# A change to a kernel

A Trainium2 kernel in Tile for eight cores. Each change is traced through the code before it is run; then its result is given, and at the end why.

## The inputs

From the reference program:

~~~python
D_MODEL = 1024
BATCH = 1
SEQ = 1024
DEPTH = 1
PLE_DIM = 256
HG_WIDTH = D_MODEL // 2
HG_KDIM = 128
HG_HEADS = HG_WIDTH // HG_KDIM
HG_VDIM = HG_WIDTH // HG_HEADS
HG_CHUNK = 64
FOX_WIDTH = D_MODEL // 2
FOX_HDIM = 64
FOX_HEADS = FOX_WIDTH // FOX_HDIM
FOX_BLOCK = 128
D_FF = 4 * D_MODEL
N_IN = 4 * HG_WIDTH + 3 * FOX_WIDTH + FOX_HEADS + 2 * D_MODEL
LN_EPS = 1e-5
RMS_EPS = 1e-6
DEEPNORM_ALPHA = (2.0 * DEPTH) ** 0.25
DEEPNORM_BETA = (8.0 * DEPTH) ** -0.25
kernel_name = "hybrid_hgrn2_fox_deepnorm_block"
_drawn_inputs = setup_float32
def setup_float32(seed: int = 0) -> dict:
    key = jax.random.key(0)
    ks = jax.random.split(key, 20)
    f32 = jnp.float32
    nrm = lambda k, shape, s: jax.random.normal(k, shape, f32) * s
    beta = DEEPNORM_BETA
    return {
        "x": nrm(ks[0], (BATCH, SEQ, D_MODEL), 1.0),
        "p": nrm(ks[1], (DEPTH, BATCH, SEQ, PLE_DIM), 1.0),
        "ln0_g": 1.0 + nrm(ks[2], (D_MODEL,), 0.02),
        "ln0_b": nrm(ks[3], (D_MODEL,), 0.02),
        "w_in": nrm(ks[4], (DEPTH, D_MODEL, N_IN), D_MODEL ** -0.5),
        "hg_lb": nrm(ks[5], (DEPTH + 1, HG_WIDTH), 1.0),
        "hg_norm_g": 1.0 + nrm(ks[6], (DEPTH, HG_WIDTH), 0.02),
        "fox_fb": jnp.linspace(1.0, 4.0, FOX_HEADS, dtype=f32)[None, :] + nrm(ks[7], (DEPTH, FOX_HEADS), 0.1),
        "w_a": nrm(ks[8], (DEPTH, HG_WIDTH, D_MODEL), beta * HG_WIDTH ** -0.5),
        "w_b": nrm(ks[9], (DEPTH, FOX_WIDTH, D_MODEL), beta * FOX_WIDTH ** -0.5),
        "w_o": nrm(ks[10], (DEPTH, D_MODEL, D_MODEL), beta * D_MODEL ** -0.5),
        "ln1_g": 1.0 + nrm(ks[11], (DEPTH, D_MODEL), 0.02),
        "ln1_b": nrm(ks[12], (DEPTH, D_MODEL), 0.02),
        "w_ff1": nrm(ks[13], (DEPTH, D_MODEL, D_FF), beta * D_MODEL ** -0.5),
        "w_ff2": nrm(ks[14], (DEPTH, D_FF, D_MODEL), beta * D_FF ** -0.5),
        "w_pg": nrm(ks[15], (DEPTH, D_MODEL, D_MODEL), D_MODEL ** -0.5),
        "w_p": nrm(ks[16], (DEPTH, PLE_DIM, D_MODEL), beta * PLE_DIM ** -0.5),
        "ln2_g": 1.0 + nrm(ks[17], (DEPTH, D_MODEL), 0.02),
        "ln2_b": nrm(ks[18], (DEPTH, D_MODEL), 0.02),
    }
def setup_float32(seed=0):
    import zlib
    import numpy as np
    out = dict(_drawn_inputs(seed))
    spreads = {}
    factors = {'ln0_g': 2.819,
     'ln0_b': 2.917,
     'hg_lb': 6.58,
     'hg_norm_g': 30.343,
     'ln1_g': 7.846,
     'ln1_b': 8.111,
     'ln2_g': 23.703,
     'ln2_b': 23.957,
     'fox_fb': 2.685,
     'w_pg': 3.901}
    for name, (base, spread) in spreads.items():
        noise = np.random.default_rng([zlib.crc32(name.encode()), seed]).standard_normal(out[name].shape)
        drawn = base * np.exp(spread * noise) if base else spread * noise
        out[name] = __import__('jax').numpy.asarray(drawn.astype(out[name].dtype))
    for name, factor in factors.items():
        out[name] = (out[name] * factor).astype(out[name].dtype)
    return out
def setup_inputs():
    return {k: jnp.asarray(v).astype(jnp.bfloat16) for k, v in setup_float32(0).items()}
~~~

## The kernel

This version passes the check below. Parts that the changes do not touch are left out, as marked.

~~~python
import contextlib
import numpy as np
import ml_dtypes
import concourse.bass as bass
import concourse.tile as tile
from concourse import mybir
F32 = mybir.dt.float32
BF = mybir.dt.bfloat16
U8 = mybir.dt.uint8
ALU = mybir.AluOpType
AF = mybir.ActivationFunctionType
X = mybir.AxisListType.X
ALPHA = 2.0 ** 0.25
GROUPS = [list(range(8))]
CHIP = ("core_a", "core_b", "hbm")
def input_shard_spec():
    return {
        "x": (None, CHIP, None),
        "p": (None, None, CHIP, None),
        "fox_fb": (None, CHIP),
        "hg_lb": (None, ("core_b", "hbm")),
        "hg_norm_g": (None, ("core_b", "hbm")),
    }
# ... lines 24 to 37 left out
    mats.append(np.eye(128, dtype=bool))
    cb = np.stack(mats, 1).astype(np.float32)
# ... lines 40 to 44 left out
    cb = np.concatenate([cb, extra], 1).astype(ml_dtypes.bfloat16)
# ... lines 46 to 57 left out
def kernel(tc, ins, outs):
    nc = tc.nc
    pid = nc.partition_id()
    E = mybir.EngineType
    with tc.manual_schedule(engines={E.PE, E.Activation, E.DVE, E.SP}):
        _kernel(tc, ins, outs, pid)
def _kernel(tc, ins, outs, pid):
# ... lines 65 to 76 left out
    def after(a, b, how=None):
        tc.add_manual_dep(a.ins, b.ins.name, how or Sync, reason="order")
    with contextlib.ExitStack() as st:
        P1 = st.enter_context(tc.sbuf_pool(name="p1", bufs=1))
        WB = st.enter_context(tc.sbuf_pool(name="wb", bufs=12))
        PS = st.enter_context(tc.psum_pool(name="ps", bufs=1))
        sa = contextlib.ExitStack()
        PA = sa.enter_context(tc.sbuf_pool(name="pa", bufs=1))
        BUFS = {"d": 2, "s": 1, "f": 2, "acc": 2, "g": 1}
        def psum(tag, dtype=F32):
            return PS.tile([128, 512 if dtype == F32 else 1024], dtype, name=tag, tag=tag, bufs=BUFS[tag])
        def wtile(n):
            t = WB.tile([128, 4096], BF, name="w8k", tag="w8k")
            return t[:].rearrange("p (k c) -> p k c", k=n)
        queued = []
        def fetch(dst, src, depth=2):
            d = nc.sync.dma_start(out=dst, in_=src)
            if len(queued) >= depth:
                after(d, queued[-depth])
            queued.append(d)
        def load(ap, n, t=None, depth=2):
            v = wtile(n) if t is None else t[:].rearrange("p (k c) -> p k c", k=n)
            r = ap.rearrange("(k p) c -> p k c", p=128)
            for a in range(2):
                ks = slice(a * n // 2, (a + 1) * n // 2)
                fetch(v[:, ks, :], r[:, ks, :], depth)
            return v
        def exchange(o, i, stream, **kw):
            with tc.collective(replica_groups=GROUPS, shared_outs=[o], sems=1, stream=stream) as cc:
                (recv,) = cc.sems
                inc = cc.remote_dma_broadcast_einops(o, i, remote_sem=recv, **kw)
                trig = cc.last_trigger
                cc.wait_inc(recv, inc, acquire=[o])
            return trig
        ngate = [0]
        def pool_marker(trig):
            t = P1.tile([1, 1], F32, name="mark%d" % ngate[0])
            ngate[0] += 1
            m = nc.gpsimd.memset(t[:], 0.0)
            after(m, trig, NoSync)
            return m
        xt = P1.tile([128, 1024], BF, name="xt", tag="xt")
        nc.sync.dma_start(out=xt[:], in_=ins["x"][0])
        idt = P1.tile([128, 128], BF, name="idt")
        nc.sync.dma_start(out=idt[:], in_=id_d[:, :])
        ident = idt[:]
        vrow = P1.tile([35, 128], BF, name="vrow")
# ... lines 124 to 127 left out
        fb = PA.tile([128, 1], BF, name="fb")
        nc.sync.dma_start(out=fb[:], in_=ins["fox_fb"][0:1, 0:1].to_broadcast([128, 1]))
        lbrow = PA.tile([128, 2, 128], BF, name="lbrow")
        nc.sync.dma_start(out=lbrow[:], in_=ins["hg_lb"][:, :].unsqueeze(0).to_broadcast([128, 2, 128]))
        wfx = PA.tile([128, 8, 193], BF, name="wfx")
# ... lines 133 to 142 left out
        def load_hg(j):
            return nc.sync.dma_start(
                out=whg[:, :, j, :],
                in_=w_in[0, :, bass.ds(head * 128 + j * 512, 128)].rearrange("(k p) c -> p k c", p=128),
            )
        eps6 = P1.tile([128, 1], F32, name="eps6")
        nc.vector.memset(eps6[:], 1e-6)
        mhalf = P1.tile([128, 1], F32, name="mhalf")
        nc.vector.memset(mhalf[:], -0.5)
        warm = P1.tile([128, 1], F32, name="warm")
        nc.scalar.activation(warm[:], eps6[:], AF.Sigmoid)
        def ln_stats(srcs, tag):
            stt = P1.tile([128, len(srcs), 6], F32, name="lnst" + tag)
            for i, s in enumerate(srcs):
                nc.vector.bn_stats(stt[:, i, :], s)
            mv = P1.tile([128, 2], F32, name="lnmv" + tag)
            nc.vector.bn_aggr(mv[:], stt[:])
            r = P1.tile([128, 3], F32, name="lnr" + tag)
            nc.vector.tensor_scalar(r[:, 0:1], mv[:, 1:2], 1e-5, None, ALU.add)
            nc.gpsimd.tensor_tensor(r[:, 1:2], r[:, 0:1], mhalf[:], ALU.pow)
            nc.vector.scalar_tensor_tensor(r[:, 2:3], mv[:, 0:1], -1.0, r[:, 1:2], ALU.mult, ALU.mult)
            return r[:, 1:2], r[:, 2:3]
        vcol = P1.tile([128, 35], F32, name="vcol")
        def transpose_affine(src, g, b, dst):
            pst = [psum("f", BF), psum("f", BF)]
            for k in range(8):
                kk = k % 4
                nc.tensor.transpose(pst[k // 4][:, kk * 128 : (kk + 1) * 128], src[:, k * 128 : (k + 1) * 128], ident)
            for k in range(4):
                sl = slice(k * 128, (k + 1) * 128)
                nc.scalar.activation(dst[:, k, :], pst[0][:, sl], AF.Identity, scale=vcol[:, g + k : g + k + 1], bias=vcol[:, b + k : b + k + 1])
                nc.vector.tensor_scalar(dst[:, 4 + k, :], pst[1][:, sl], vcol[:, g + 4 + k : g + 5 + k], vcol[:, b + 4 + k : b + 5 + k], ALU.mult, ALU.add)
        psv0 = psum("d", BF)
        nc.tensor.transpose(psv0[:, 0:35], vrow[:], ident[0:35, 0:35])
        rstd, nmr = ln_stats([xt[:, 0:512], xt[:, 512:1024]], "0")
        xn = P1.tile([128, 1024], BF, name="xn", tag="xn")
        nc.vector.tensor_scalar(xn[:, 512:1024], xt[:, 512:1024], rstd, nmr, ALU.mult, ALU.add)
        nc.scalar.activation(xn[:, 0:512], xt[:, 0:512], AF.Identity, scale=rstd, bias=nmr)
        nc.vector.tensor_copy(vcol[:], psv0[:, 0:35])
        hown = P1.tile([128, 8, 128], BF, name="hown")
        transpose_affine(xn, 0, 8, hown)
        hall = P1.tile([128, 8, 8, 128], BF, name="hall", tag="hall")
# ... lines 185 to 191 left out
        after(load_hg(1), mk)
        load_hg(0)
        load_hg(3)
        cf = PA.tile([128, 2, 128], F32, name="cf")
        nc.sync.dma_start(out=cf[:], in_=cf_d[:, :].rearrange("p (m c) -> p m c", m=2))
        cb = P1.tile([128, 15, 128], BF, name="cb")
# ... lines 198 to 200 left out
        mu8 = PA.tile([128, 6, 128], U8, name="mu8")
        nc.sync.dma_start(out=mu8[:], in_=mu_d[:, :].rearrange("p (m c) -> p m c", m=6))
        gww = WB.tile([128, 4096], BF, name="w8k", tag="w8k")
        gw = gww[:, 0:2048].rearrange("p (k c) -> p k c", k=8)
        wp = gww[:, 2048:4096].rearrange("p (k c) -> p k c", k=2)
        nc.sync.dma_start(out=gw, in_=w_in[0, :, bass.ds(pid * 256 + 3592, 256)].rearrange("(k p) c -> p k c", p=128))
        pt = PA.tile([128, 256], BF, name="pt")
        nc.sync.dma_start(out=pt[:], in_=ins["p"][0, 0])
        nc.sync.dma_start(out=wp, in_=ins["w_p"][0].rearrange("(k p) c -> p k c", p=128))
        hhalf = wtile(4).rearrange("p r (k t) -> p r k t", k=8)
        wa = load(ins["w_a"][0], 4)
        wb64 = P1.tile([64, 8, 1024], BF, name="wb64")
        for a in range(2):
            fetch(wb64[:, 4 * a : 4 * a + 4, :], ins["w_b"][0].rearrange("(k p) c -> p k c", p=64)[:, 4 * a : 4 * a + 4, :])
        wo = [load(ins["w_o"][0, :, c * 512 : (c + 1) * 512], 8) for c in range(2)]
        wf1 = [load(ins["w_ff1"][0, :, c * 512 : (c + 1) * 512], 8) for c in range(6)]
        lbd = PA.tile([128, 2, 128], F32, name="lbd")
        nc.vector.tensor_tensor(lbd[:, 0, :], lbrow[:, 0, :], lbrow[:, 1, :], ALU.subtract)
        lbc = PA.tile([128, 3], F32, name="lbc")
# ... lines 220 to 226 left out
        fbf = PA.tile([128, 1], F32, name="fbf")
        nc.vector.tensor_copy(fbf[:], fb[:])
        qa = PA.tile([128, 1024], BF, name="qa")
        ka = PA.tile([128, 1024], BF, name="ka")
        nc.gpsimd.memset(qa[64:96, :], 0.0)
        nc.gpsimd.memset(ka[64:96, :], 0.0)
        nc.gpsimd.memset(qa[64:67, :], 1.0)
        nc.gpsimd.memset(qa[96:128, :], 0.0)
        nc.gpsimd.memset(ka[96:128, :], 0.0)
        nc.gpsimd.memset(ka[96:99, :], 1.0)
        va = PA.tile([128, 8, 128], BF, name="va")
        nc.gpsimd.memset(va[:], 1.0)
        fxl = PA.tile([128, 8], F32, name="fxl")
        stall = PA.tile([128, 9, 128], BF, name="stall")
        nc.gpsimd.memset(stall[:, 0, :], 0.0)
# ... lines 242 to 245 left out
        for g in range(2):
            ps = psum("f")
            for r in range(4):
                for k in range(8):
                    nc.tensor.matmul(ps[:, r * 65 : r * 65 + 65], hall[:, g * 4 + r, k, :], wfx[:, k, 128:193], start=(k == 0), stop=(k == 7))
            psv = ps[:, 0:260].rearrange("p (r c) -> p r c", r=4)
            nc.vector.tensor_copy(fxl[:, g * 4 : g * 4 + 4], psv[:, :, 64])
            nc.scalar.copy(va[:, g * 4 : g * 4 + 4, 0:64], psv[:, :, 0:64])
        ps = psum("d")
# ... lines 255 to 257 left out
        lf = PA.tile([128, 4, 128], F32, name="lf")
        lff = lf[:].rearrange("p c k -> p (c k)")
# ... lines 260 to 265 left out
        sgf = PA.tile([128, 512], F32, name="sgf", tag="sg32", bufs=2)
        nc.scalar.activation(sgf[:], psf[:], AF.Sigmoid)
        kT = PA.tile([128, 512], BF, name="kT")
# ... lines 269 to 272 left out
        sgq = PA.tile([128, 512], F32, name="sgq", tag="sg32", bufs=2)
        nc.scalar.activation(sgq[:], psq[:], AF.Sigmoid)
        qT = PA.tile([128, 512], BF, name="qT")
# ... lines 276 to 279 left out
        sgg = PA.tile([128, 512], F32, name="sgg", tag="sg32", bufs=2)
        nc.scalar.activation(sgg[:], psg[:], AF.Sigmoid)
        og = PA.tile([128, 512], F32, name="og")
        nc.vector.scalar_tensor_tensor(og[:], psg[:], hngf, sgg[:], ALU.mult, ALU.mult)
        lh = PA.tile([128, 4, 128], BF, name="lh")
        ll = PA.tile([128, 4, 128], BF, name="ll")
        fsm = PA.tile([128, 6, 8], F32, name="fsm")
        nc.vector.tensor_scalar(fsm[:, 0, :], fxl[:], fbf[:], None, ALU.add)
        nc.vector.scalar_tensor_tensor(fsm[:, 1, :], fsm[:, 0, :], -1.0, fsm[:, 0, :], ALU.mult, ALU.max)
        nc.vector.tensor_scalar(fsm[:, 0, :], fsm[:, 0, :], 0.0, None, ALU.min)
        nc.vector.memset(fsm[:, 3, 0:1], 0.0)
        nc.vector.memset(fsm[:, 4, :], 1.0)
        nc.scalar.preload_act_table_set("natural_log_exp_and_others")
        nc.scalar.activation(lff, lff, AF.Ln)
        nc.scalar.copy(lh[:].rearrange("p c k -> p (c k)"), lff)
        nc.vector.tensor_tensor(ll[:], lf[:], lh[:], ALU.subtract)
        nc.scalar.activation(fsm[:, 1, :], fsm[:, 1, :], AF.Exp, scale=-1.0)
        nc.scalar.activation(fsm[:, 1, :], fsm[:, 1, :], AF.Ln, bias=1.0)
        nc.vector.tensor_tensor(fsm[:, 2, :], fsm[:, 1, :], fsm[:, 0, :], ALU.subtract)
        nc.vector.tensor_tensor_scan(fsm[:, 3, 1:8], fsm[:, 4, 0:7], fsm[:, 2, 0:7], 0.0, ALU.mult, ALU.add)
        for c in range(2):
            ps = psum("f")
            for k in range(8):
                nc.tensor.matmul(ps[:], wfx[:, k, 0:128], hall[:, c * 4 : c * 4 + 4, k, :], start=(k == 0), stop=(k == 7))
            nc.vector.tensor_copy(ka[0:64, c * 512 : (c + 1) * 512], ps[64:128, :])
            nc.scalar.activation(qa[0:64, c * 512 : (c + 1) * 512], ps[0:64, :], AF.Copy, scale=0.125)
        c3 = PA.tile([128, 8, 3], BF, name="c3")
        cr = PA.tile([128, 8], F32, name="cr")
        def fox_c():
            psc = psum("g")
            nc.tensor.matmul(psc[:, 0:8], cf[:, 0, :], fsm[:, 2, :], start=True, stop=False)
            nc.tensor.matmul(psc[:, 0:8], cf[:, 1, :], fsm[:, 3, :], start=False, stop=True)
            nc.vector.tensor_copy(c3[:, :, 0], psc[:, 0:8])
            nc.vector.tensor_tensor(cr[:], psc[:, 0:8], c3[:, :, 0], ALU.subtract)
            nc.vector.tensor_copy(c3[:, :, 1], cr[:])
            nc.vector.tensor_tensor(c3[:, :, 2], cr[:], c3[:, :, 1], ALU.subtract)
        def fox_crow(c):
            ps = psum("f")
            for b in range(4):
                nc.tensor.matmul(ps[0:3, b * 128 : (b + 1) * 128], c3[:, c * 4 + b, :], ident, start=True, stop=True)
            nc.scalar.copy(ka[64:67, c * 512 : (c + 1) * 512], ps[0:3, :])
        def halves(t, h):
            return t[:].rearrange("p (b two h) -> p b two h", two=2, h=h)
        etile = {}
        def D(name, terms):
            ps = psum("d")
            for c in range(4):
                mm = [(m, s, src) for (m, s) in terms[c] for src in (lh, ll)]
                for n, (m, s, src) in enumerate(mm):
                    nc.tensor.matmul(ps[:, c * 128 : (c + 1) * 128], src[:, s, :], cb[:, m, :], start=(n == 0), stop=(n == len(mm) - 1))
            e = PA.tile([128, 512], BF, name="E", tag="E", bufs=3)
            nc.scalar.activation(e[:], ps[:], AF.Exp)
            etile[name] = e
        TERMS = {lev: [[(lev, c)] for c in range(4)] for lev in range(7)}
# ... lines 334 to 337 left out
        SEQ = ["suf"] + list(range(7)) + ["l128", "l256", "pre"]
        ks = PA.tile([128, 512], BF, name="ks")
        kst = PA.tile([128, 4, 128], BF, name="kst")
        stt = PA.tile([128, 128], BF, name="stt")
        sT = PA.tile([128, 4, 128], BF, name="sT")
        s128 = PA.tile([128, 2, 128], BF, name="s128")
        s256 = PA.tile([128, 2, 256], BF, name="s256")
        qp = PA.tile([128, 512], BF, name="qp")
        hsel = PA.tile([128, 128], BF, name="hsel")
        vv = PA.tile([128, 4, 128], BF, name="vv")
        wt = {}
        def proj_v():
            psv = psum("g")
            for c in range(4):
                for k in range(8):
                    nc.tensor.matmul(psv[:, c * 128 : (c + 1) * 128], hhalf[:, c, k, :], whg[:, k, 2, :], start=(k == 0), stop=(k == 7))
            nc.scalar.copy(vv[:].rearrange("p c k -> p (c k)"), psv[:])
        def state():
            pst = psum("s", BF)
            for c in range(4):
                nc.tensor.transpose(pst[:, c * 128 : (c + 1) * 128], ks[:, c * 128 : (c + 1) * 128], ident)
            nc.vector.tensor_copy(kst[:].rearrange("p c k -> p (c k)"), pst[:, 0:512])
        def state2():
            pss = psum("s")
            for c in range(4):
                nc.tensor.matmul(pss[:, 0:128], kst[:, c, :], vv[:, c, :], start=(c == 0), stop=(c == 3))
            nc.vector.tensor_copy(stt[:], pss[:, 0:128])
            exchange(stall[:, 1:9, :], stt[:], "st", repeat="R p f -> S p R f")
        def diag():
            ps = psum("s")
            for c in range(4):
                sl = slice(c * 128, (c + 1) * 128)
                nc.tensor.matmul(ps[:, sl], kT[:, sl], qT[:, sl], start=True, stop=True)
            nc.vector.tensor_tensor(sT[:], ps[:].rearrange("p (c t) -> p c t", c=4), idt[:].unsqueeze(1).to_broadcast([128, 4, 128]), ALU.mult)
        def W(name):
            e = etile[name]
            if name == "suf":
                nc.vector.tensor_tensor(ks[:], e[:], kT[:], ALU.mult)
                return
            if name == "pre":
                nc.vector.tensor_tensor(qp[:], e[:], qT[:], ALU.mult)
                return
            h = {"l128": 128, "l256": 256}.get(name) or 1 << name
            w = PA.tile([128, 512], BF, name="W", tag="W", bufs=3)
            ev, wv, qv, kv = halves(e, h), halves(w, h), halves(qT, h), halves(kT, h)
            nc.gpsimd.tensor_tensor(wv[:, :, 0, :], ev[:, :, 0, :], kv[:, :, 0, :], ALU.mult)
            nc.vector.tensor_tensor(wv[:, :, 1, :], ev[:, :, 1, :], qv[:, :, 1, :], ALU.mult)
            wt[name] = w
        def S(name):
            if name == "suf":
                state()
                return
            if name == "pre":
                return
            w = wt[name]
            ps = psum("s")
            pv = ps[:].rearrange("p (c t) -> p c t", c=4)
            if name == "l128":
                for c in range(2):
                    nc.tensor.matmul(ps[:, c * 128 : (c + 1) * 128], w[:, c * 256 : c * 256 + 128], w[:, c * 256 + 128 : c * 256 + 256], start=True, stop=True)
                nc.vector.tensor_copy(s128[:].rearrange("p c t -> p (c t)"), ps[:, 0:256])
                return
            if name == "l256":
                for c in range(2):
                    nc.tensor.matmul(ps[:, c * 256 : (c + 1) * 256], w[:, c * 128 : (c + 1) * 128], w[:, 256:512], start=True, stop=True)
                nc.vector.tensor_copy(s256[:].rearrange("p c t -> p (c t)"), ps[:])
                return
            for c in range(4):
                sl = slice(c * 128, (c + 1) * 128)
                nc.tensor.matmul(ps[:, sl], w[:, sl], w[:, sl], start=True, stop=True)
            if name < 5:
                nc.vector.copy_predicated(sT[:], mu8[:, name : name + 1, :].to_broadcast([128, 4, 128]), pv)
            elif name == 5:
                for o in (0, 64):
                    nc.vector.tensor_copy(sT[o : o + 32, :, o + 32 : o + 64], pv[o : o + 32, :, o + 32 : o + 64])
            else:
                nc.vector.tensor_copy(sT[0:64, :, 64:128], pv[0:64, :, 64:128])
        mx = PA.tile([128, 8], F32, name="mx")
        m2 = PA.tile([128, 8, 2], BF, name="m2")
        mr = PA.tile([128, 8], F32, name="mr")
        ob = PA.tile([64, 8, 128], BF, name="ob")
        def FM(i):
            mm = PA.tile([128, 2], F32, name="mm", tag="mm", bufs=3)
# ... lines 421 to 430 left out
            if nch == 2:
                nc.vector.tensor_tensor(mx[:, i : i + 1], mm[:, 0:1], mm[:, 1:2], ALU.max)
        def FR(c):
            s4 = slice(4 * c, 4 * c + 4)
            nc.vector.tensor_scalar(m2[:, s4, 0], mx[:, s4], -1.0, None, ALU.mult)
            nc.vector.scalar_tensor_tensor(mr[:, s4], mx[:, s4], -1.0, m2[:, s4, 0], ALU.mult, ALU.subtract)
            nc.vector.tensor_copy(m2[:, s4, 1], mr[:, s4])
            ps = psum("f")
            for b in range(4):
                nc.tensor.matmul(ps[0:2, b * 128 : (b + 1) * 128], m2[:, 4 * c + b, :], ident, start=True, stop=True)
            nc.vector.tensor_copy(qa[96:98, c * 512 : (c + 1) * 512], ps[0:2, :])
        pts = {}
        po = {}
        def FE(c, j):
            if j == 0:
                po[c] = psum("acc")
            t0 = max(j * 128, c * 512)
            n = (c + 1) * 512 - t0
            ps = psum("f")
            dg = j >= 4 * c
            nc.tensor.matmul(ps[:, 0:n], ka[:, j * 128 : (j + 1) * 128], qa[:, t0 : t0 + n], start=True, stop=not dg)
            if dg:
                nc.tensor.matmul(ps[:, 0:128], ident, cb[:, 12, :], start=False, stop=True)
            p = PA.tile([128, 512], BF, name="PT", tag="PT", bufs=3)
            nc.scalar.activation(p[:, 0:n], ps[:, 0:n], AF.Exp)
            pts[c, j] = p, t0, n
            if j > 0:
                FA(c, j - 1)
        def FA(c, j):
            p, t0, n = pts[c, j]
            nc.tensor.matmul(po[c][:, t0 - c * 512 : 512], va[:, j, :], p[:, 0:n], start=(j == 0), stop=(j == 4 * c + 3))
        def FEND(c):
            FA(c, 4 * c + 3)
            rc = PA.tile([64, 512], F32, name="rc", tag="rc", bufs=2)
            nc.scalar.activation(rc[:], po[c][64:128, :], AF.Ln)
            nc.scalar.activation(rc[:], rc[:], AF.Exp, scale=-1.0)
            nc.vector.tensor_tensor(ob[:, 4 * c : 4 * c + 4, :].rearrange("p r t -> p (r t)"), po[c][0:64, :], rc[:], ALU.mult)
        gs = PA.tile([128, 8, 2, 128], BF, name="gs")
        gT = P1.tile([128, 16, 128], BF, name="gT")
        def G(n):
            i, c = n // 2, n % 2
            ps = psum("g")
            for k in range(8):
                nc.tensor.matmul(ps[:], gw[:, k, i * 128 : (i + 1) * 128], hall[:, c * 4 : c * 4 + 4, k, :], start=(k == 0), stop=(k == 7))
            nc.scalar.copy(gs[:, 4 * c : 4 * c + 4, i, :], ps[:].rearrange("p (r t) -> p r t", r=4))
            if n == 3:
                exchange(
                    gT[:].rearrange("p (r i) t -> p r (i t)", r=8),
                    gs[:].rearrange("p r i t -> p r (i t)"),
                    "ga",
                    rearrange="R P S F -> S P R F",
                )
        pp = P1.tile([128, 1024], BF, name="pp", tag="xn")
        ptT = PA.tile([128, 2, 128], BF, name="ptT")
        def PP(n):
            if n == 0:
                ps = psum("g", BF)
                for k in range(2):
                    nc.tensor.transpose(ps[:, k * 128 : (k + 1) * 128], pt[:, k * 128 : (k + 1) * 128], ident)
                nc.scalar.copy(ptT[:].rearrange("p k t -> p (k t)"), ps[:, 0:256])
                return
            c = n - 1
            ps = psum("g")
            for k in range(2):
                nc.tensor.matmul(ps[:], ptT[:, k, :], wp[:, k, c * 512 : (c + 1) * 512], start=(k == 0), stop=(k == 1))
            nc.scalar.copy(pp[:, c * 512 : (c + 1) * 512], ps[:])
# ... lines 497 to 503 left out
        fill = {
            0: [(FM, 0), (FM, 1)],
            1: [(state2,), (FM, 2), (FM, 3), (FR, 0)],
            2: [(G, 0), (FE, 0, 0), (FM, 4)],
            3: [(G, 1), (FE, 0, 1), (FM, 5)],
            4: [(G, 2), (FE, 0, 2), (FM, 6)],
            5: [(G, 3), (FE, 0, 3), (FM, 7), (FR, 1)],
            6: [(FEND, 0), (PP, 0), (FE, 1, 0), (FE, 1, 1)],
            7: [(FE, 1, 2), (PP, 1), (FE, 1, 3)],
            8: [(FE, 1, 4), (PP, 2), (FE, 1, 5)],
            9: [(FE, 1, 6), (FE, 1, 7)],
            10: [(FEND, 1)],
# ... lines 516 to 526 left out
        yb = P1.tile([64, 8, 128], BF, name="yb", tag="xt")
        exchange(yb[:], ob[:], "yb", rearrange="R P S F -> S P R F")
# ... lines 529 to 538 left out
        osq = PA.tile([128, 512], BF, name="osq")
        nc.scalar.activation(osq[:], pso[:], AF.Square)
        psn = psum("d")
        nc.tensor.matmul(psn[:], ones_b, osq[:], start=True, stop=True)
        rr = PA.tile([128, 512], F32, name="rr")
        nc.scalar.activation(rr[:], psn[:], AF.Ln, scale=1.0 / 128, bias=eps6[:])
        nc.scalar.activation(rr[:], rr[:], AF.Exp, scale=-0.5)
        nc.vector.tensor_tensor(rr[:], rr[:], og[:], ALU.mult)
        ysend = PA.tile([128, 8, 128], BF, name="ysend")
# ... lines 548 to 550 left out
        ya = P1.tile([128, 8, 128], BF, name="ya")
        exchange(ya[:], ysend[:], "ya", rearrange="R P S F -> S P R F")
        sa.close()
        PB = st.enter_context(tc.sbuf_pool(name="pb", bufs=1, reuse_waits="tile"))
        def load2(ap):
            t = PB.tile([128, 4096], BF, name="wf2", tag="wf2", bufs=2)
            return load(ap, 4, t, 4)
        wf1 += [load(ins["w_ff1"][0, :, c * 512 : (c + 1) * 512], 8) for c in range(6, 8)]
        wf2 = [load2(ins["w_ff2"][0, c * 512 : (c + 1) * 512, :]) for c in range(2)]
        gb2 = PB.tile([128, 2, 1024], BF, name="gb2")
# ... lines 561 to 564 left out
        sg = PB.tile([128, 2048], BF, name="sgate")
        gTf = gT[:].rearrange("p b t -> p (b t)")
        for j in (2, 3, 0, 1):
            nc.scalar.activation(sg[:, j * 512 : (j + 1) * 512], gTf[:, j * 512 : (j + 1) * 512], AF.Sigmoid)
        yah = PB.tile([128, 4, 128], BF, name="yah")
        mgT = PB.tile([128, 8, 128], BF, name="mgT")
        tBs = []
        for c in range(2):
            psB = psum("f")
            for b in range(4):
                ch = slice((4 * c + b) * 128, (4 * c + b + 1) * 128)
                for k in range(8):
                    nc.tensor.matmul(psB[:, b * 128 : (b + 1) * 128], wb64[:, k, ch], yb[:, k, :], start=(k == 0), stop=(k == 7))
            tB = PB.tile([128, 512], BF, name="tB", tag="tB", bufs=2)
            nc.vector.tensor_tensor(tB[:], psB[:], sg[:, 1024 + c * 512 : 1024 + (c + 1) * 512], ALU.mult)
            tBs.append(tB)
        nc.vector.tensor_copy(yah[:].rearrange("p r t -> p (r t)"), ya[:].rearrange("p r t -> p (r t)")[:, bass.ds(half * 512, 512)])
        for c in range(2):
# ... lines 583 to 587 left out
            tA = PB.tile([128, 512], BF, name="tA", tag="tA", bufs=2)
            nc.vector.tensor_tensor(tA[:], psA[:], sg[:, c * 512 : (c + 1) * 512], ALU.mult)
            nc.vector.tensor_tensor(mgT[:, 4 * c : 4 * c + 4, :].rearrange("p k t -> p (k t)"), tA[:], tBs[c][:], ALU.add)
        def residual(ps, src, c, stop):
            for k in range(4):
                for a in (13, 14):
                    nc.tensor.matmul(ps[:, k * 128 : (k + 1) * 128], src[:, 4 * c + k, :], cb[:, a, :], start=False, stop=stop and a == 14 and k == 3)
        z = [psum("acc") for c in range(2)]
        for kh in range(2):
            for c in range(2):
                for k in range(4 * kh, 4 * kh + 4):
                    nc.tensor.matmul(z[c][:], mgT[:, k, :], wo[c][:, k, :], start=(k == 0), stop=False)
                if kh == 1:
                    residual(z[c], hown, c, True)
        rstd, nmr = ln_stats([z[0][:], z[1][:]], "1")
        h1n = PB.tile([128, 1024], BF, name="h1n")
        nc.scalar.activation(h1n[:, 0:512], z[0][:], AF.Identity, scale=rstd, bias=nmr)
        nc.vector.tensor_scalar(h1n[:, 512:1024], z[1][:], rstd, nmr, ALU.mult, ALU.add)
        h1T = PB.tile([128, 8, 128], BF, name="h1T")
        transpose_affine(h1n, 16, 24, h1T)
        ff = PB.tile([128, 32, 128], BF, name="ff")
        for g in range(8):
# ... lines 610 to 613 left out
            rl = PB.tile([128, 512], F32, name="rl", tag="rl", bufs=2)
            nc.scalar.activation(rl[:], ps[:], AF.Relu)
            nc.vector.tensor_tensor(ff[:, g * 4 : g * 4 + 4, :].rearrange("p f t -> p (f t)"), rl[:], ps[:], ALU.mult)
        ple = PB.tile([128, 1024], BF, name="ple")
        for c in range(2):
# ... lines 619 to 621 left out
            sp = PB.tile([128, 512], BF, name="sp", tag="sp", bufs=2)
            nc.scalar.activation(sp[:], ps[:], AF.Sigmoid)
            nc.vector.tensor_tensor(ple[:, c * 512 : (c + 1) * 512], sp[:], pp[:, c * 512 : (c + 1) * 512], ALU.mult)
        z2 = [psum("acc") for c in range(2)]
        def ff2(c, fk, last=False):
            nc.tensor.matmul(z2[c][:], ff[:, fk, :], wf2[fk // 4][:, fk % 4, c * 512 : (c + 1) * 512], start=(fk == 0), stop=last)
        for fk in range(24):
# ... lines 629 to 636 left out
        rstd, nmr = ln_stats([z2[0][:], z2[1][:]], "2")
        y = PB.tile([128, 1024], BF, name="y")
        yn = [PB.tile([128, 512], BF, name="yn", tag="yn", bufs=2) for c in range(2)]
        nc.scalar.activation(yn[1][:], z2[1][:], AF.Identity, scale=rstd, bias=nmr)
        nc.vector.tensor_scalar(yn[0][:], z2[0][:], rstd, nmr, ALU.mult, ALU.add)
        for c in range(2):
            cs = slice(c * 512, (c + 1) * 512)
            yg = PB.tile([128, 512], BF, name="yg", tag="yg", bufs=2)
            nc.vector.tensor_tensor(yg[:], yn[c][:], gb2[:, 0, cs], ALU.mult)
            nc.vector.tensor_tensor(y[:, cs], yg[:], gb2[:, 1, cs], ALU.add)
        yall = P1.tile([128, 8, 1024], BF, name="yall", tag="hall")
        exchange(yall[:], y[:], "yo", repeat="R p f -> S p R f")
        nc.sync.dma_start(out=out[0].rearrange("(r p) d -> p r d", p=128), in_=yall[:])
~~~

## The check

Each version is built for the chip and then run in the instruction-level simulator with its race detector on. The run must end, and the outputs must be finite and agree with the reference within bounds. A version can fail by a data race, a semaphore race, a deadlock, NaN or inf, wrong values, a read of memory that it has not written, or a refusal by the build. The simulator fills memory that was never written with NaN and refuses most reads of bytes that still belong to an earlier tile. Tile gives a tile its slot at its first write; tiles of one tag take their slots in the order in which the code first writes them, while other ready work may be reordered; a deadlock over slots is found when the kernel is built.

## Change 1, to the kernel above

~~~diff
--- before.py
+++ after.py
@@ -4,6 +4,11 @@
 import concourse.bass as bass
 import concourse.tile as tile
 from concourse import mybir
+from concourse.libnrt import (
+    PhysicalAddress,
+    get_dma_mask_from_physical,
+    logical_to_physical_core_id,
+)
 F32 = mybir.dt.float32
 BF = mybir.dt.bfloat16
 U8 = mybir.dt.uint8
@@ -78,7 +83,7 @@
         tc.add_manual_dep(a.ins, b.ins.name, how or Sync, reason="order")
     with contextlib.ExitStack() as st:
         P1 = st.enter_context(tc.sbuf_pool(name="p1", bufs=1))
-        WB = st.enter_context(tc.sbuf_pool(name="wb", bufs=12))
+        WB = st.enter_context(tc.sbuf_pool(name="wb", bufs=13))
         PS = st.enter_context(tc.psum_pool(name="ps", bufs=1))
         sa = contextlib.ExitStack()
         PA = sa.enter_context(tc.sbuf_pool(name="pa", bufs=1))
@@ -147,10 +152,11 @@
             )
         eps6 = P1.tile([128, 1], F32, name="eps6")
         nc.vector.memset(eps6[:], 1e-6)
-        mhalf = P1.tile([128, 1], F32, name="mhalf")
-        nc.vector.memset(mhalf[:], -0.5)
-        warm = P1.tile([128, 1], F32, name="warm")
-        nc.scalar.activation(warm[:], eps6[:], AF.Sigmoid)
+        eps5 = P1.tile([128, 1], F32, name="eps5")
+        nc.vector.memset(eps5[:], 1e-5)
+        lnexp = "natural_log_exp_and_others"
+        nc.scalar.preload_act_table_set(lnexp)
+        last_rstd = []
         def ln_stats(srcs, tag):
             stt = P1.tile([128, len(srcs), 6], F32, name="lnst" + tag)
             for i, s in enumerate(srcs):
@@ -158,8 +164,8 @@
             mv = P1.tile([128, 2], F32, name="lnmv" + tag)
             nc.vector.bn_aggr(mv[:], stt[:])
             r = P1.tile([128, 3], F32, name="lnr" + tag)
-            nc.vector.tensor_scalar(r[:, 0:1], mv[:, 1:2], 1e-5, None, ALU.add)
-            nc.gpsimd.tensor_tensor(r[:, 1:2], r[:, 0:1], mhalf[:], ALU.pow)
+            nc.scalar.activation(r[:, 0:1], mv[:, 1:2], AF.Ln, bias=eps5[:])
+            last_rstd.append(nc.scalar.activation(r[:, 1:2], r[:, 0:1], AF.Exp, scale=-0.5))
             nc.vector.scalar_tensor_tensor(r[:, 2:3], mv[:, 0:1], -1.0, r[:, 1:2], ALU.mult, ALU.mult)
             return r[:, 1:2], r[:, 2:3]
         vcol = P1.tile([128, 35], F32, name="vcol")
@@ -176,8 +182,8 @@
         nc.tensor.transpose(psv0[:, 0:35], vrow[:], ident[0:35, 0:35])
         rstd, nmr = ln_stats([xt[:, 0:512], xt[:, 512:1024]], "0")
         xn = P1.tile([128, 1024], BF, name="xn", tag="xn")
-        nc.vector.tensor_scalar(xn[:, 512:1024], xt[:, 512:1024], rstd, nmr, ALU.mult, ALU.add)
-        nc.scalar.activation(xn[:, 0:512], xt[:, 0:512], AF.Identity, scale=rstd, bias=nmr)
+        for c in range(2):
+            nc.vector.tensor_scalar(xn[:, c * 512 : (c + 1) * 512], xt[:, c * 512 : (c + 1) * 512], rstd, nmr, ALU.mult, ALU.add)
         nc.vector.tensor_copy(vcol[:], psv0[:, 0:35])
         hown = P1.tile([128, 8, 128], BF, name="hown")
         transpose_affine(xn, 0, 8, hown)
@@ -189,6 +195,11 @@
             repeat="R p f -> S p R f",
         )
         mk = pool_marker(ag)
+        def spin(n, tag="g"):
+            ps = psum(tag)
+            for _ in range(n):
+                nc.tensor.matmul(ps[:], ident, hown[:, 0:4, :], start=True, stop=True)
+        spin(12)
         after(load_hg(1), mk)
         load_hg(0)
         load_hg(3)
@@ -204,14 +215,12 @@
         gw = gww[:, 0:2048].rearrange("p (k c) -> p k c", k=8)
         wp = gww[:, 2048:4096].rearrange("p (k c) -> p k c", k=2)
         nc.sync.dma_start(out=gw, in_=w_in[0, :, bass.ds(pid * 256 + 3592, 256)].rearrange("(k p) c -> p k c", p=128))
-        pt = PA.tile([128, 256], BF, name="pt")
+        pt = P1.tile([128, 256], BF, name="pt")
         nc.sync.dma_start(out=pt[:], in_=ins["p"][0, 0])
         nc.sync.dma_start(out=wp, in_=ins["w_p"][0].rearrange("(k p) c -> p k c", p=128))
         hhalf = wtile(4).rearrange("p r (k t) -> p r k t", k=8)
         wa = load(ins["w_a"][0], 4)
-        wb64 = P1.tile([64, 8, 1024], BF, name="wb64")
-        for a in range(2):
-            fetch(wb64[:, 4 * a : 4 * a + 4, :], ins["w_b"][0].rearrange("(k p) c -> p k c", p=64)[:, 4 * a : 4 * a + 4, :])
+        wb = load(ins["w_b"][0], 4)
         wo = [load(ins["w_o"][0, :, c * 512 : (c + 1) * 512], 8) for c in range(2)]
         wf1 = [load(ins["w_ff1"][0, :, c * 512 : (c + 1) * 512], 8) for c in range(6)]
         lbd = PA.tile([128, 2, 128], F32, name="lbd")
@@ -228,29 +237,29 @@
         nc.vector.tensor_copy(fbf[:], fb[:])
         qa = PA.tile([128, 1024], BF, name="qa")
         ka = PA.tile([128, 1024], BF, name="ka")
-        nc.gpsimd.memset(qa[64:96, :], 0.0)
-        nc.gpsimd.memset(ka[64:96, :], 0.0)
-        nc.gpsimd.memset(qa[64:67, :], 1.0)
-        nc.gpsimd.memset(qa[96:128, :], 0.0)
-        nc.gpsimd.memset(ka[96:128, :], 0.0)
-        nc.gpsimd.memset(ka[96:99, :], 1.0)
         va = PA.tile([128, 8, 128], BF, name="va")
-        nc.gpsimd.memset(va[:], 1.0)
         fxl = PA.tile([128, 8], F32, name="fxl")
         stall = PA.tile([128, 9, 128], BF, name="stall")
-        nc.gpsimd.memset(stall[:, 0, :], 0.0)
+        m0 = nc.gpsimd.memset(qa[64:96, :], 0.0)
+        after(m0, last_rstd[0])
+        with tc.issue_after(m0.ins):
+            nc.gpsimd.memset(ka[64:96, :], 0.0)
+            nc.gpsimd.memset(qa[64:67, :], 1.0)
+            nc.gpsimd.memset(qa[96:128, :], 0.0)
+            nc.gpsimd.memset(ka[96:128, :], 0.0)
+            nc.gpsimd.memset(ka[96:99, :], 1.0)
+            nc.gpsimd.memset(va[:], 1.0)
+            nc.gpsimd.memset(stall[:, 0, :], 0.0)
         nc.vector.tensor_copy(
             hhalf.rearrange("p r k t -> p (r k t)"),
             hall[:].rearrange("p r k t -> p (r k t)")[:, bass.ds(half * 4096, 4096)],
         )
-        for g in range(2):
+        for c in range(2):
             ps = psum("f")
-            for r in range(4):
-                for k in range(8):
-                    nc.tensor.matmul(ps[:, r * 65 : r * 65 + 65], hall[:, g * 4 + r, k, :], wfx[:, k, 128:193], start=(k == 0), stop=(k == 7))
-            psv = ps[:, 0:260].rearrange("p (r c) -> p r c", r=4)
-            nc.vector.tensor_copy(fxl[:, g * 4 : g * 4 + 4], psv[:, :, 64])
-            nc.scalar.copy(va[:, g * 4 : g * 4 + 4, 0:64], psv[:, :, 0:64])
+            for k in range(8):
+                nc.tensor.matmul(ps[:], wfx[:, k, 0:128], hall[:, c * 4 : c * 4 + 4, k, :], start=(k == 0), stop=(k == 7))
+            nc.vector.tensor_copy(ka[0:64, c * 512 : (c + 1) * 512], ps[64:128, :])
+            nc.scalar.activation(qa[0:64, c * 512 : (c + 1) * 512], ps[0:64, :], AF.Copy, scale=0.125)
         ps = psum("d")
         for c in range(4):
             for k in range(8):
@@ -281,28 +290,27 @@
         nc.scalar.activation(sgg[:], psg[:], AF.Sigmoid)
         og = PA.tile([128, 512], F32, name="og")
         nc.vector.scalar_tensor_tensor(og[:], psg[:], hngf, sgg[:], ALU.mult, ALU.mult)
+        for g in range(2):
+            ps = psum("f")
+            for r in range(4):
+                for k in range(8):
+                    nc.tensor.matmul(ps[:, r * 65 : r * 65 + 65], hall[:, g * 4 + r, k, :], wfx[:, k, 128:193], start=(k == 0), stop=(k == 7))
+            psv = ps[:, 0:260].rearrange("p (r c) -> p r c", r=4)
+            nc.vector.tensor_copy(fxl[:, g * 4 : g * 4 + 4], psv[:, :, 64])
+            nc.scalar.copy(va[:, g * 4 : g * 4 + 4, 0:64], psv[:, :, 0:64])
         lh = PA.tile([128, 4, 128], BF, name="lh")
-        ll = PA.tile([128, 4, 128], BF, name="ll")
         fsm = PA.tile([128, 6, 8], F32, name="fsm")
+        nc.scalar.preload_act_table_set(lnexp)
+        nc.scalar.activation(lh[:].rearrange("p c k -> p (c k)"), lff, AF.Ln)
         nc.vector.tensor_scalar(fsm[:, 0, :], fxl[:], fbf[:], None, ALU.add)
         nc.vector.scalar_tensor_tensor(fsm[:, 1, :], fsm[:, 0, :], -1.0, fsm[:, 0, :], ALU.mult, ALU.max)
         nc.vector.tensor_scalar(fsm[:, 0, :], fsm[:, 0, :], 0.0, None, ALU.min)
         nc.vector.memset(fsm[:, 3, 0:1], 0.0)
         nc.vector.memset(fsm[:, 4, :], 1.0)
-        nc.scalar.preload_act_table_set("natural_log_exp_and_others")
-        nc.scalar.activation(lff, lff, AF.Ln)
-        nc.scalar.copy(lh[:].rearrange("p c k -> p (c k)"), lff)
-        nc.vector.tensor_tensor(ll[:], lf[:], lh[:], ALU.subtract)
         nc.scalar.activation(fsm[:, 1, :], fsm[:, 1, :], AF.Exp, scale=-1.0)
         nc.scalar.activation(fsm[:, 1, :], fsm[:, 1, :], AF.Ln, bias=1.0)
         nc.vector.tensor_tensor(fsm[:, 2, :], fsm[:, 1, :], fsm[:, 0, :], ALU.subtract)
         nc.vector.tensor_tensor_scan(fsm[:, 3, 1:8], fsm[:, 4, 0:7], fsm[:, 2, 0:7], 0.0, ALU.mult, ALU.add)
-        for c in range(2):
-            ps = psum("f")
-            for k in range(8):
-                nc.tensor.matmul(ps[:], wfx[:, k, 0:128], hall[:, c * 4 : c * 4 + 4, k, :], start=(k == 0), stop=(k == 7))
-            nc.vector.tensor_copy(ka[0:64, c * 512 : (c + 1) * 512], ps[64:128, :])
-            nc.scalar.activation(qa[0:64, c * 512 : (c + 1) * 512], ps[0:64, :], AF.Copy, scale=0.125)
         c3 = PA.tile([128, 8, 3], BF, name="c3")
         cr = PA.tile([128, 8], F32, name="cr")
         def fox_c():
@@ -324,10 +332,10 @@
         def D(name, terms):
             ps = psum("d")
             for c in range(4):
-                mm = [(m, s, src) for (m, s) in terms[c] for src in (lh, ll)]
-                for n, (m, s, src) in enumerate(mm):
-                    nc.tensor.matmul(ps[:, c * 128 : (c + 1) * 128], src[:, s, :], cb[:, m, :], start=(n == 0), stop=(n == len(mm) - 1))
-            e = PA.tile([128, 512], BF, name="E", tag="E", bufs=3)
+                mm = terms[c]
+                for n, (m, s) in enumerate(mm):
+                    nc.tensor.matmul(ps[:, c * 128 : (c + 1) * 128], lh[:, s, :], cb[:, m, :], start=(n == 0), stop=(n == len(mm) - 1))
+            e = PA.tile([128, 512], BF, name="E", tag="E", bufs=4)
             nc.scalar.activation(e[:], ps[:], AF.Exp)
             etile[name] = e
         TERMS = {lev: [[(lev, c)] for c in range(4)] for lev in range(7)}
@@ -467,13 +475,17 @@
             nc.vector.tensor_tensor(ob[:, 4 * c : 4 * c + 4, :].rearrange("p r t -> p (r t)"), po[c][0:64, :], rc[:], ALU.mult)
         gs = PA.tile([128, 8, 2, 128], BF, name="gs")
         gT = P1.tile([128, 16, 128], BF, name="gT")
+        gps = {}
         def G(n):
-            i, c = n // 2, n % 2
-            ps = psum("g")
-            for k in range(8):
+            i, c, h = n // 4, n // 2 % 2, n % 2
+            if h == 0:
+                gps[0] = psum("g")
+            ps = gps[0]
+            for k in range(4 * h, 4 * h + 4):
                 nc.tensor.matmul(ps[:], gw[:, k, i * 128 : (i + 1) * 128], hall[:, c * 4 : c * 4 + 4, k, :], start=(k == 0), stop=(k == 7))
-            nc.scalar.copy(gs[:, 4 * c : 4 * c + 4, i, :], ps[:].rearrange("p (r t) -> p r t", r=4))
-            if n == 3:
+            if h == 1:
+                nc.scalar.copy(gs[:, 4 * c : 4 * c + 4, i, :], ps[:].rearrange("p (r t) -> p r t", r=4))
+            if n == 7:
                 exchange(
                     gT[:].rearrange("p (r i) t -> p r (i t)", r=8),
                     gs[:].rearrange("p r i t -> p r (i t)"),
@@ -481,7 +493,7 @@
                     rearrange="R P S F -> S P R F",
                 )
         pp = P1.tile([128, 1024], BF, name="pp", tag="xn")
-        ptT = PA.tile([128, 2, 128], BF, name="ptT")
+        ptT = P1.tile([128, 2, 128], BF, name="ptT")
         def PP(n):
             if n == 0:
                 ps = psum("g", BF)
@@ -502,17 +514,17 @@
         fox_crow(1)
         diag()
         fill = {
-            0: [(FM, 0), (FM, 1)],
-            1: [(state2,), (FM, 2), (FM, 3), (FR, 0)],
-            2: [(G, 0), (FE, 0, 0), (FM, 4)],
-            3: [(G, 1), (FE, 0, 1), (FM, 5)],
-            4: [(G, 2), (FE, 0, 2), (FM, 6)],
-            5: [(G, 3), (FE, 0, 3), (FM, 7), (FR, 1)],
-            6: [(FEND, 0), (PP, 0), (FE, 1, 0), (FE, 1, 1)],
-            7: [(FE, 1, 2), (PP, 1), (FE, 1, 3)],
-            8: [(FE, 1, 4), (PP, 2), (FE, 1, 5)],
-            9: [(FE, 1, 6), (FE, 1, 7)],
-            10: [(FEND, 1)],
+            0: [(FM, 0), (G, 0)],
+            1: [(state2,), (FM, 1), (G, 1)],
+            2: [(FM, 2), (G, 2)],
+            3: [(FM, 3), (G, 3), (FR, 0)],
+            4: [(FE, 0, 0), (G, 4), (FM, 4)],
+            5: [(FE, 0, 1), (G, 5), (FM, 5)],
+            6: [(FE, 0, 2), (G, 6), (FM, 6)],
+            7: [(FE, 0, 3), (G, 7), (FM, 7)],
+            8: [(FEND, 0), (FR, 1)],
+            9: [(FE, 1, 0), (FE, 1, 1)],
+            10: [(FE, 1, 2)],
         }
         for n, name in enumerate(SEQ):
             W(name)
@@ -524,8 +536,6 @@
             S(name)
             for x in f[len(f) // 2 :]:
                 x[0](*x[1:])
-        yb = P1.tile([64, 8, 128], BF, name="yb", tag="xt")
-        exchange(yb[:], ob[:], "yb", rearrange="R P S F -> S P R F")
         slot = half * (head + 1)
         nc.vector.tensor_copy(hsel[:], stall[:].rearrange("p r v -> p (r v)")[:, bass.ds(slot * 128, 128)])
         pso = psum("acc")
@@ -538,6 +548,8 @@
             nc.tensor.matmul(pso[:, 256:512], vv[:, c, :], s256[:, c, :], start=False, stop=(c == 1))
         osq = PA.tile([128, 512], BF, name="osq")
         nc.scalar.activation(osq[:], pso[:], AF.Square)
+        FE(1, 3)
+        FE(1, 4)
         psn = psum("d")
         nc.tensor.matmul(psn[:], ones_b, osq[:], start=True, stop=True)
         rr = PA.tile([128, 512], F32, name="rr")
@@ -550,6 +562,20 @@
         nc.vector.tensor_copy(yv[:, 512:1024], yv[:, 0:512])
         ya = P1.tile([128, 8, 128], BF, name="ya")
         exchange(ya[:], ysend[:], "ya", rearrange="R P S F -> S P R F")
+        FE(1, 5)
+        FE(1, 6)
+        FE(1, 7)
+        FEND(1)
+        yb = P1.tile([128, 8, 128], BF, name="yb", tag="xt")
+        exchange(yb[0:64], ob[:], "yb", rearrange="R P S F -> S P R F")
+        def residual(ps, src, c, first):
+            for k in range(4):
+                for a in (13, 14):
+                    nc.tensor.matmul(ps[:, k * 128 : (k + 1) * 128], src[:, 4 * c + k, :], cb[:, a, :], start=first and a == 13 and k == 0, stop=False)
+        spin(4)
+        z = [psum("acc") for c in range(2)]
+        for c in range(2):
+            residual(z[c], hown, c, True)
         sa.close()
         PB = st.enter_context(tc.sbuf_pool(name="pb", bufs=1, reuse_waits="tile"))
         def load2(ap):
@@ -566,19 +592,11 @@
         gTf = gT[:].rearrange("p b t -> p (b t)")
         for j in (2, 3, 0, 1):
             nc.scalar.activation(sg[:, j * 512 : (j + 1) * 512], gTf[:, j * 512 : (j + 1) * 512], AF.Sigmoid)
+        nc.scalar.preload_act_table_set(lnexp)
         yah = PB.tile([128, 4, 128], BF, name="yah")
         mgT = PB.tile([128, 8, 128], BF, name="mgT")
-        tBs = []
-        for c in range(2):
-            psB = psum("f")
-            for b in range(4):
-                ch = slice((4 * c + b) * 128, (4 * c + b + 1) * 128)
-                for k in range(8):
-                    nc.tensor.matmul(psB[:, b * 128 : (b + 1) * 128], wb64[:, k, ch], yb[:, k, :], start=(k == 0), stop=(k == 7))
-            tB = PB.tile([128, 512], BF, name="tB", tag="tB", bufs=2)
-            nc.vector.tensor_tensor(tB[:], psB[:], sg[:, 1024 + c * 512 : 1024 + (c + 1) * 512], ALU.mult)
-            tBs.append(tB)
         nc.vector.tensor_copy(yah[:].rearrange("p r t -> p (r t)"), ya[:].rearrange("p r t -> p (r t)")[:, bass.ds(half * 512, 512)])
+        tAs = []
         for c in range(2):
             psA = psum("d")
             for b in range(4):
@@ -587,18 +605,26 @@
                     nc.tensor.matmul(psA[:, b * 128 : (b + 1) * 128], wa[:, k, ch], yah[:, k, :], start=(k == 0), stop=(k == 3))
             tA = PB.tile([128, 512], BF, name="tA", tag="tA", bufs=2)
             nc.vector.tensor_tensor(tA[:], psA[:], sg[:, c * 512 : (c + 1) * 512], ALU.mult)
-            nc.vector.tensor_tensor(mgT[:, 4 * c : 4 * c + 4, :].rearrange("p k t -> p (k t)"), tA[:], tBs[c][:], ALU.add)
-        def residual(ps, src, c, stop):
-            for k in range(4):
-                for a in (13, 14):
-                    nc.tensor.matmul(ps[:, k * 128 : (k + 1) * 128], src[:, 4 * c + k, :], cb[:, a, :], start=False, stop=stop and a == 14 and k == 3)
-        z = [psum("acc") for c in range(2)]
+            tAs.append(tA)
+        ypair = yb[:].rearrange("p (j two) t -> p j two t", two=2)
+        nc.vector.tensor_copy(ypair[64:128, :, 0, :], ypair[0:64, :, 1, :])
+        for c in range(2):
+            psB = psum("f")
+            for b in range(4):
+                ch = slice((4 * c + b) * 128, (4 * c + b + 1) * 128)
+                for k in range(4):
+                    nc.tensor.matmul(psB[:, b * 128 : (b + 1) * 128], wb[:, k, ch], ypair[:, k, 0, :], start=(k == 0), stop=(k == 3))
+            tB = PB.tile([128, 512], BF, name="tB", tag="tB", bufs=2)
+            nc.vector.tensor_tensor(tB[:], psB[:], sg[:, 1024 + c * 512 : 1024 + (c + 1) * 512], ALU.mult)
+            nc.vector.tensor_tensor(mgT[:, 4 * c : 4 * c + 4, :].rearrange("p k t -> p (k t)"), tAs[c][:], tB[:], ALU.add)
         for kh in range(2):
             for c in range(2):
                 for k in range(4 * kh, 4 * kh + 4):
-                    nc.tensor.matmul(z[c][:], mgT[:, k, :], wo[c][:, k, :], start=(k == 0), stop=False)
-                if kh == 1:
-                    residual(z[c], hown, c, True)
+                    nc.tensor.matmul(z[c][:], mgT[:, k, :], wo[c][:, k, :], start=False, stop=(k == 7))
+        PP(0)
+        PP(1)
+        PP(2)
+        spin(6)
         rstd, nmr = ln_stats([z[0][:], z[1][:]], "1")
         h1n = PB.tile([128, 1024], BF, name="h1n")
         nc.scalar.activation(h1n[:, 0:512], z[0][:], AF.Identity, scale=rstd, bias=nmr)
@@ -622,6 +648,7 @@
             sp = PB.tile([128, 512], BF, name="sp", tag="sp", bufs=2)
             nc.scalar.activation(sp[:], ps[:], AF.Sigmoid)
             nc.vector.tensor_tensor(ple[:, c * 512 : (c + 1) * 512], sp[:], pp[:, c * 512 : (c + 1) * 512], ALU.mult)
+        nc.scalar.preload_act_table_set(lnexp)
         z2 = [psum("acc") for c in range(2)]
         def ff2(c, fk, last=False):
             nc.tensor.matmul(z2[c][:], ff[:, fk, :], wf2[fk // 4][:, fk % 4, c * 512 : (c + 1) * 512], start=(fk == 0), stop=last)
@@ -635,15 +662,33 @@
             for fk in range(24, 32):
                 ff2(c, fk, fk == 31)
         rstd, nmr = ln_stats([z2[0][:], z2[1][:]], "2")
-        y = PB.tile([128, 1024], BF, name="y")
         yn = [PB.tile([128, 512], BF, name="yn", tag="yn", bufs=2) for c in range(2)]
         nc.scalar.activation(yn[1][:], z2[1][:], AF.Identity, scale=rstd, bias=nmr)
         nc.vector.tensor_scalar(yn[0][:], z2[0][:], rstd, nmr, ALU.mult, ALU.add)
+        y = [PB.tile([128, 512], BF, name="y", tag="y", bufs=2) for c in range(2)]
         for c in range(2):
             cs = slice(c * 512, (c + 1) * 512)
             yg = PB.tile([128, 512], BF, name="yg", tag="yg", bufs=2)
             nc.vector.tensor_tensor(yg[:], yn[c][:], gb2[:, 0, cs], ALU.mult)
-            nc.vector.tensor_tensor(y[:, cs], yg[:], gb2[:, 1, cs], ALU.add)
-        yall = P1.tile([128, 8, 1024], BF, name="yall", tag="hall")
-        exchange(yall[:], y[:], "yo", repeat="R p f -> S p R f")
-        nc.sync.dma_start(out=out[0].rearrange("(r p) d -> p r d", p=128), in_=yall[:])
+            nc.vector.tensor_tensor(y[c][:], yg[:], gb2[:, 1, cs], ALU.add)
+        yall = P1.tile([128, 2, 8, 512], BF, name="yall", tag="hall")
+        with tc.collective(replica_groups=GROUPS, shared_outs=[yall[:]], sems=2, stream="yo") as cc:
+            for arm in tc.SwitchCoreId([mybir.EngineType.Pool]):
+                me = arm.logical % 8
+                to = logical_to_physical_core_id(arm.logical - me, arm.node_id_4)
+                pa = PhysicalAddress.from_phys(to, node_id=arm.node_id_4)
+                mask = get_dma_mask_from_physical(arm.pa.phys, to)
+                for c in range(2):
+                    cc.remote_dma(yall[:, c, me, :], y[c][:], remote_sem=cc.sems[c], pid=pa.pnc, routing_id=pa.rid, dma_engine_mask=mask)
+                if me == 0:
+                    inc = 0
+                    for r in range(8):
+                        fr = logical_to_physical_core_id(arm.logical + r, arm.node_id_4)
+                        inc += bin(get_dma_mask_from_physical(fr, to)).count("1")
+                    for c in range(2):
+                        cc.wait_inc(cc.sems[c], inc, acquire=[yall[:, c]])
+        for c in range(2):
+            nc.sync.dma_start(
+                out=out[0].rearrange("(r p) d -> p r d", p=128)[:, :, c * 512 : (c + 1) * 512],
+                in_=yall[:, c],
+            )
~~~

### Trace

1. The hunks in order.
- Imports: three `libnrt` names.
- `WB` bufs 12 to 13, tag `w8k`.
- LayerNorm: `mhalf`, the Pool `pow` and `warm` go. `eps5`, ACT Ln/Exp and table preloads come.
- `xn`: both halves on DVE.
- `spin`: dummy matmuls into tag `g`.
- `pt`, `ptT` move to P1. `wb64` becomes `wb`, a WB tile.
- Pool memsets are ordered behind `last_rstd[0]`.
- The q/k and v/gate projections swap places.
- `ll` goes, `lh` comes straight from Ln, and tag `E` gets 4 buffers.
- `G` is split into eight half pieces. The `fill` table is rewritten.
- FE(1,3..7), FEND(1) and the `yb` exchange move behind `pso`. The residual moves to the start of `z`.
- The B branch uses 128-row pairs. PP moves behind `z`.
- `y` becomes two tiles, and the last exchange becomes a gather to one core with two semaphores.

2. Space. `wb64` took 8·1024·2 = 16384 bytes per partition of P1. One more WB buffer takes 8192, and `pt` and `ptT` take 512 each. In PA, `ll` returns 1024 and `E` takes 1024. `yall` is 2·8·512·2 = 16384, as before. The sum falls.

3. WB slots. Named `w8k` tiles include gww, hhalf, wa, wb, two wo, six wf1 (12), then two late wf1. Whether `whg` is another is left out; with it the first group is 13. Can the late loads block? gww now lives until PP(2), but hhalf ends at `proj_v`. If the seventh or eighth wf1 load waited for PP(2), SP would hold back wf2 and gb2 behind it. PP reads `pt`, `wp` and `ident`, all loaded earlier, and `z` before it reads `wo`, loaded earlier. No cycle forms.

4. LayerNorm. `activation(r[:,0:1], mv[:,1:2], AF.Ln, bias=eps5[:])`, then Exp with scale -0.5, gives (var+1e-5)^-0.5. `eps5` is memset first. Operands are SBUF [128,1] fp32. The Trainium skill's ScalarE page names a set holding both exp and ln. Identity needs no new anchor. The later preloads follow the sigmoids of `sg` and `sp`. Legal.

5. `spin`. `ident` times `hown[:, 0:4, :]` gives 512 fp32 columns, one bank of `g`, start and stop each time. Nobody reads it, and `hown` is complete after `transpose_affine`. The bank is freed for the next `g` user.

6. Pool memsets. All names exist before `m0`. `qa[64:67]` to 1.0 follows `qa[64:96]` to 0.0 in the text. The ACT copy into `va[..., 0:64]` is a tracked overwrite after `memset(va)`. `m0` waits for an ACT result that needs no Pool work now that `pow` is gone, so no circle.

7. Projections and `lh`. `ka[0:64]` and `qa[0:64]` read `wfx` and `hall` only. `fxl` is written before `fsm[:, 0, :]` reads it. Does dropping `ll` break values? `lh` rounds each log gate by at most about 2^-8 relative. A sum of same-sign terms keeps that relative bound, so an exponent of -4 is off by under 0.02, and strongly negative sums give factors near zero. A modest error against bf16 outputs; the bounds are not shown.

8. `G`. n=0: i=0, c=0, h=0 takes the bank, k=0..3 with start. n=1: k=4..7, stop, copy. n=3 ends c=1; n=7 ends i=1, c=1 and sends. All four (i,c) blocks of `gs` are filled. Between halves no printed fill entry takes tag `g`: state2 uses `s`, FM's allocation is partly left out, FE and FR use `f`. PP is after the loop. No slot circle appears.

9. Fill order. FR(0) sits at 3, after FM 0..3, before FE(0,0) at 4. FM 7 at 7 precedes FR(1) at 8, and FE(1,0) comes at 9. FEND(0) at 8 follows FE(0,3). FE(1,2) at 10, then 3 and 4 behind `osq`, 5..7 behind `ya`. Each FE consumes the previous PT, so three PT slots suffice.

10. Tag `acc`, two banks: po[0], po[1], pso, z[0], z[1], z2[0], z2[1]. pso follows FEND(0)'s read. z follows the last `pso` read and FEND(1). Both are emitted earlier, so the queues do not cross.

11. Residual in `z`. Only k=0, a=13 has start. It clears the 2 KiB bank's bits; k=1..3 at a=13 then overwrite, and a=14 adds. By the PSUM page of the Trainium skill that is the lawful first-start form. Later `z` matmuls add over 512 columns and stop at k=7. Calls for z2 are left out. `ff2` starts at fk=0 and stops at fk=31; a false fourth argument leaves start and stop false.

12. B branch. `yb[0:64]` receives eight heads. `ypair[64:128, :, 0, :]` takes the odd heads from partitions 0–63. `wb` row k·128+p puts head 2k on p<64 and 2k+1 above. `ypair[:, k, 0, :]` matches, and every byte read is written. The copy stays ordered by the `yb` acquire and precedes the matmuls.

13. PP. `ptT` and `pt` are now in P1, so `sa.close()` does not touch them. `pp` is complete before `ple`.

14. Final gather. For arm 3: me=3, `to` is group core 0, and two DMAs write core 0's `yall[:, c, 3, :]`, each with its own semaphore. Core 0 sums the mask popcounts for r=0..7 and waits on both, acquiring `yall[:, c]`. Each sender uses the mask of its own physical pair, so the sum matches what arrives if each engine posts one. Separate semaphores per half prevent a mixed count. All 8 blocks and both halves are covered on core 0, and the output column slices match.

15. What of cores 1..7? They have no `wait_inc` and nobody writes their `yall`, yet their `dma_start(out=out..., in_=yall[:, c])` runs. The slot's bytes were written as `hall`, so they are finite. `shared_outs=[yall[:]]` declares the tile on every core, which may settle ownership. If ownership follows actual bytes, those reads are refused; if every core's output is compared, they are wrong. Printed lines do not close this. The gather to one core makes sense only if core 0's output is the result.

16. Weighing. Steps 2 to 13 show no break. The riskiest new access is the unfilled `yall` read on seven cores; the closest closing line is `shared_outs=[yall[:]]`, with `cc.wait_inc(cc.sems[c], inc, acquire=[yall[:, c]])` securing core 0. Rounding of `lh` is second. A pass is the likelier forecast; the chief alternative is a refused stale read.

Verdict before the run: it passes the check (chance of passing: 63 in 100).

### Result

The version read memory that it had not written, or went out of bounds.

~~~text
concourse.bass_interp.WorkerFailure: Worker process crashed during simulation: 2 (exit code 1), 3 (exit code 1), 4 (exit code 1), 5 (exit code 1), 6 (exit code 1), 7 (exit code 1), 8 (exit code 1)
Worker 2 raised RuntimeError: Attempt to read data for sbuf tensor yall_1586 (id: 164) accessed memory that's potentially conflicting with
- hall_176 (line 190, id: 21)
(The other workers' errors are in this exception's `raised`, and on stderr.)
~~~

## Trying a fix

Step 15 found it: workers 2 to 8, likely cores 1 to 7, load `yall_1586` (id 164) over bytes still held by `hall_176` (id 21). Every core stores `out`, so every core must receive both halves. A guarded store would leave seven outputs unwritten.

~~~diff
--- before.py
+++ after.py
@@ -674,18 +674,7 @@
         yall = P1.tile([128, 2, 8, 512], BF, name="yall", tag="hall")
         with tc.collective(replica_groups=GROUPS, shared_outs=[yall[:]], sems=2, stream="yo") as cc:
-            for arm in tc.SwitchCoreId([mybir.EngineType.Pool]):
-                me = arm.logical % 8
-                to = logical_to_physical_core_id(arm.logical - me, arm.node_id_4)
-                pa = PhysicalAddress.from_phys(to, node_id=arm.node_id_4)
-                mask = get_dma_mask_from_physical(arm.pa.phys, to)
-                for c in range(2):
-                    cc.remote_dma(yall[:, c, me, :], y[c][:], remote_sem=cc.sems[c], pid=pa.pnc, routing_id=pa.rid, dma_engine_mask=mask)
-                if me == 0:
-                    inc = 0
-                    for r in range(8):
-                        fr = logical_to_physical_core_id(arm.logical + r, arm.node_id_4)
-                        inc += bin(get_dma_mask_from_physical(fr, to)).count("1")
-                    for c in range(2):
-                        cc.wait_inc(cc.sems[c], inc, acquire=[yall[:, c]])
+            incs = [cc.remote_dma_broadcast_einops(yall[:, c], y[c][:], remote_sem=cc.sems[c], repeat="R p f -> S p R f") for c in range(2)]
+            for c in range(2):
+                cc.wait_inc(cc.sems[c], incs[c], acquire=[yall[:, c]])
         for c in range(2):
             nc.sync.dma_start(
~~~

Each core now receives eight [128, 512] blocks per half, and each store waits for its own half's count, so all 16384 bytes per partition of `yall` are written before they are read. Space is unchanged. The new risk is two broadcasts inside one collective, which no printed line does. The error also hid the value check, where the dropped `ll` is the chief doubt. Both risks look smaller than the fault removed. Chance of passing: 80 in 100.

The patched version passed the check.

The run bears out that delivering both halves to all cores ends the refused read; the patched version was not run on a chip. It cures the fault but gives up the gather to one core. "every core must receive both halves" is too strong: confining the store loop to the gathering core also stops that read. The guess that seven unwritten outputs would matter rests on which cores' outputs are compared, which is not printed.

## Why change 1 failed

The deciding rule is in the stated check: most reads of bytes that still belong to an earlier tile are refused, the store's read of `yall` here among them. `yall` takes the slot of `hall` by `tag="hall"`. Before the change, the broadcast `exchange(yall[:], y[:], "yo", repeat="R p f -> S p R f")` filled it on every core, so the store that every core runs was safe.

On a chip the seven cores would store old `hall` bytes into `out`. Whether that spoils the result depends on whether `out` is shared or per core, which is not printed; not run.

The trace in hindsight. Step 15 reached the exact access, then left the matter open because `shared_outs=[yall[:]]` "may settle ownership", and step 16 promoted that to "the closest closing line". That was assumed: a declared output is not a write. Step 15's remark that the bytes "are finite" was no defence under the check's rule.

Step 14's "waits on both" is loose: by default `wait_inc` executes nothing and only declares a count, for which core 0's later reads and writes of `yall[:, c]` wait, here its stores. On the other seven cores the join after the arms pads the count up to the same total, so it adds no data behind their stores. Step 3's tile list leaves `whg` uncertain, which is fair. Step 2's sum stands. The patched version passed with the dropped `ll` in place, so the rounding of `lh` that step 16 ranked second stays within the check's bounds.

To carry over. When a broadcast is turned into a gather to one core, list for each remaining core who writes the destination tile before every later read; if nobody does, either confine the read to the gathering core or deliver the data to every core that reads.
